# A change to a kernel

A Trainium2 kernel in Tile. Each change is traced through the code before it is run; then its result is given, and at the end why.

## The inputs

From the reference program:

~~~python
D_MODEL = 2048
BATCH = 1
SEQ = 512
DEPTH = 1
PLE_DIM = 256
RW_HEADS = 16
RW_HEAD_DIM = 64
RW_WIDTH = RW_HEADS * RW_HEAD_DIM
DECAY_LORA = 64
AAA_LORA = 64
FOX_HEADS = 16
FOX_HEAD_DIM = 64
FOX_WIDTH = FOX_HEADS * FOX_HEAD_DIM
Q_BLOCK = 128
NORM_EPS = 1e-6
GN_EPS = 64e-5
RW_COLS = 4 * RW_WIDTH + DECAY_LORA + AAA_LORA
FOX_COLS = 4 * FOX_WIDTH + FOX_HEADS
GATE_COLS = 2 * D_MODEL
N_IN = RW_COLS + FOX_COLS + GATE_COLS
kernel_name = 'hybrid_rwkv7_fox_gated_merge'
_first_inputs = setup_inputs
_narrow_inputs = setup_inputs
~~~

The reference program's inputs, by name, type and shape:

~~~text
x: float32 [1, 512, 2048]
p: float32 [1, 1, 512, 256]
norm_g: float32 [1, 2048]
w_in: float32 [1, 2048, 12432]
rw_shift_mu: float32 [1, 4224]
rw_w0: float32 [1, 1024]
rw_w_lora_up: float32 [1, 64, 1024]
rw_a0: float32 [1, 1024]
rw_a_lora_up: float32 [1, 64, 1024]
rw_k_k: float32 [1, 1024]
rw_k_a: float32 [1, 1024]
rw_r_k: float32 [1, 16, 64]
rw_ln_g: float32 [1, 1024]
rw_ln_b: float32 [1, 1024]
fox_b_f: float32 [1, 16]
w_up_rwkv: float32 [1, 1024, 2048]
w_up_fox: float32 [1, 1024, 2048]
w_out: float32 [1, 2048, 2048]
ple_proj: float32 [1, 256, 2048]
ple_gate_w: float32 [1, 2048, 2048]
ple_norm_g: float32 [1, 2048]
final_norm_g: float32 [2048]
~~~

## The kernel

This version passes the check below. Parts that the changes do not touch are left out, as marked.

~~~python
import math
from contextlib import ExitStack
import numpy as np
import concourse.bass as bass
import concourse.tile as tile
from concourse import mybir
from concourse.masks import make_identity
F32 = mybir.dt.float32
F32R = mybir.dt.float32r
AF = mybir.ActivationFunctionType
ALU = mybir.AluOpType
AX = mybir.AxisListType
PSUM = bass.MemoryType.PSUM
DRAM = bass.MemoryType.DRAM
P = 128
T = 512
D = 2048
KT = D // P
NPAIR = 8
NC = 8
C0 = math.exp(-0.5)
NORM_EPS = 1e-6
GN_EPS = 64e-5
NEG = -3.0e38
EARLY = 6
PC_NG, PC_PNG, PC_FNG = 0, 16, 32
PC_MU = 48
PC_W0, PC_A0, PC_KK, PC_KA, PC_RK = 81, 89, 97, 105, 113
PC_LNG, PC_LNB = 121, 137
PC_BF = 153
PC_N = 154
LAT = 1.0
class Tensor:
    def __init__(self, eng):
        self.eng, self.t = eng, 0.0
    def matmul(self, out, lhsT, rhs, start, stop):
        m, n = lhsT.free_size(), rhs.free_size()
        self.eng.matmul(out, lhsT, rhs, start=start, stop=stop)
        if rhs.dtype == F32R:
            self.t += max(m / 1.2, n / 2.4) + 3
        else:
            self.t += max(2 * m / 1.2, 4 * n / 2.4) + 6
    def transpose(self, out, in_, ident):
        self.eng.transpose(out, in_, ident)
        self.t += 110
class Streams:
    WAIT = "wait"
    def __init__(self, pe):
        self.pe, self.live = pe, []
    def spawn(self, gen):
        self.live.append([self.pe.t, gen])
    def drive(self, main):
        waiting = False
        while True:
# ... lines 55 to 65 left out
            try:
                waiting = next(main) == self.WAIT
            except StopIteration:
                break
        assert not self.live
def build(tc, a, out, dbg=None):
    nc = tc.nc
    ctx = ExitStack()
    dbg = dbg or {}
    v, s, g, dma = nc.vector, nc.scalar, nc.gpsimd, nc.sync
    pe = Tensor(nc.tensor)
    const = ctx.enter_context(tc.tile_pool(name="const", bufs=1))
    wp = ctx.enter_context(tc.tile_pool(name="wp", bufs=3))
    dr = ctx.enter_context(tc.tile_pool(name="dr", bufs=2, space=DRAM))
    act = ctx.enter_context(tc.tile_pool(name="act", bufs=32))
    psm = ctx.enter_context(tc.tile_pool(name="psm", bufs=2, space=PSUM))
    slabs = []
    AHEAD = 4
    made = [0]
    def plan(src, n, nk=KT, slab=8):
        ids = []
        for c in range(0, nk, slab):
            k = min(slab, nk - c)
            raw = [src[n, :, c * P : (c + k) * P], None]
            for j in range(0, k, 4):
                ids.append(len(slabs))
                slabs.append([raw, j, min(4, k - j), None])
        return ids
    def piece(i):
        while made[0] <= min(i + min(AHEAD, 1 + i), len(slabs) - 1):
            one = slabs[made[0]]
            raw, j, k, _ = one
            if raw[1] is None:
                w = raw[0].free_size()
                raw[1] = wp.tile([P, 1024], F32, tag="raw", bufs=2, name=f"raw{made[0]}")
                dma.dma_start(raw[1][:, :w], raw[0])
            n = k * P
            src = raw[1][:, j * P : j * P + n]
            hi = wp.tile([P, 512], F32R, tag="hi", bufs=5, name=f"hi{made[0]}")
            lo = wp.tile([P, 512], F32R, tag="lo", bufs=5, name=f"lo{made[0]}")
            s.copy(hi[:, :n], src)
            v.tensor_tensor(lo[:, :n], src, hi[:, :n].bitcast(F32), op=ALU.subtract)
            one[3] = (hi, lo)
            made[0] += 1
        return slabs[i][3]
    def step(ps, w, x, start, stop):
        pe.matmul(ps, w[0], x[0], start=start, stop=False)
        pe.matmul(ps, w[0], x[1], start=False, stop=False)
        pe.matmul(ps, w[1], x[0], start=False, stop=stop)
    def product(ps, ids, xs):
        n = len(xs)
        for kt in range(n):
            hi, lo = piece(ids[kt // 4])
            k = slice((kt % 4) * P, (kt % 4 + 1) * P)
            step(ps, (hi[:, k], lo[:, k]), xs[kt], kt == 0, kt == n - 1)
            yield
    def psmain(name):
        return psm.tile([P, T], F32, tag="main", name=name)
    w_lora, w_rw, w_fx, w_gate, w_up, w_out, w_pp, w_pg = [], {}, {}, {}, {}, [], [], []
    def lay_plan():
        first, second = plan(a["w_lora"], 0, slab=4), plan(a["w_mix"], 0, slab=4)
        slabs[:] = [slabs[i] for pair in zip(first, second) for i in pair]
        w_lora.extend(range(0, 8, 2))
        w_rw[0, 0] = range(1, 8, 2)
        for p in range(NPAIR):
            for i in range(4):
                if (p, i) != (0, 0):
                    w_rw[p, i] = plan(a["w_mix"], 8 * p + i)
            for i in range(4):
                w_fx[p, i] = plan(a["w_mix"], 8 * p + 4 + i)
        for n in range(KT + EARLY):
            if n < KT:
                w_gate[0, n] = plan(a["w_gate"], n)
            if n >= EARLY:
                w_up[0, n - EARLY] = plan(a["w_up_rw"], n - EARLY, 8)
        for n in range(KT):
            w_gate[1, n] = plan(a["w_gate"], KT + n)
            w_up[1, n] = plan(a["w_up_fox"], n, 8)
        for n in range(KT):
            w_out.append(plan(a["w_out"], n))
        for n in range(KT):
            if n % 4 == 0:
                w_pp.append(plan(a["w_pp"], n // 4, 8))
            w_pg.append(plan(a["w_pg"], n))
    lay_plan()
    pc = const.tile([P, PC_N], F32, name="pc")
    nc.scalar.dma_start(pc, a["pc"])
    ident = const.tile([P, P], F32, name="ident")
    make_identity(nc, ident)
    ones = const.tile([P, P], F32, name="ones")
    g.memset(ones, 1.0)
    bones = const.tile([P, P], F32, name="bones")
    g.memset(bones, 0.0)
    g.memset(bones[0:64, 0:64], 1.0)
    g.memset(bones[64:128, 64:128], 1.0)
    incl = const.tile([P, P], F32, name="incl")
    g.affine_select(out=incl, in_=ones, pattern=[[1, P]], compare_op=ALU.is_ge, fill=0.0, base=0, channel_multiplier=-1)
    sm = const.tile([P, P], F32, name="sm")
    for h in range(2):
        hs = slice(64 * h, 64 * h + 64)
        g.affine_select(out=sm[hs, 0:64], in_=ones[hs, 0:64], pattern=[[1, 64]], compare_op=ALU.is_gt, fill=0.0, base=0, channel_multiplier=-1)
        g.affine_select(out=sm[hs, 64:128], in_=ones[hs, 0:64], pattern=[[1, 64]], compare_op=ALU.is_ge, fill=0.0, base=0, channel_multiplier=-1)
    rmask = const.tile([P, NC, 64], F32, name="rmask")
    g.memset(rmask, 1.0)
    g.memset(rmask[:, :, 0:1], 0.0)
    ninit = const.tile([P, 8, 32], F32, name="ninit")
# ... lines 172 to 175 left out
    mhalf = const.tile([P, NC], F32, name="mhalf")
    g.memset(mhalf, -0.5)
    omu = const.tile([P, 33], F32, name="omu")
    v.tensor_scalar(omu, pc[:, PC_MU : PC_MU + 33], -1.0, 1.0, op0=ALU.mult, op1=ALU.add)
    hwa = const.tile([P, 16], F32, name="hwa")
    v.tensor_scalar(hwa, pc[:, PC_W0 : PC_W0 + 16], 0.5, None, op0=ALU.mult)
    omka = const.tile([P, 8], F32, name="omka")
    v.tensor_scalar(omka, pc[:, PC_KA : PC_KA + 8], -1.0, 1.0, op0=ALU.mult, op1=ALU.add)
    def rsqrt_mean(pool, ps, dst):
        m = pool.tile([P, T], F32, tag="sq", bufs=2, name="rs_m")
        y2 = pool.tile([P, T], F32, tag="sq", bufs=2, name="rs_y2")
        v.tensor_scalar(m, ps, 1.0 / D, NORM_EPS, op0=ALU.mult, op1=ALU.add)
        s.activation(dst, m, AF.Ln)
        s.activation(dst, dst, AF.Exp, scale=-0.5)
        v.tensor_tensor(y2, dst, dst, op=ALU.mult)
        v.tensor_tensor(y2, y2, m, op=ALU.mult)
        v.tensor_scalar(y2, y2, -0.5, 1.5, op0=ALU.mult, op1=ALU.add)
        v.tensor_tensor(dst, dst, y2, op=ALU.mult)
    rb = const.tile([P, T], F32, name="rb")
    la = const.tile([P, T], F32, name="la")
    lup = const.tile([P, 1024], F32, name="lup")
    cq = const.tile([P, 4, 16], F32, name="cq")
    cdr = dr.tile([16, T], F32, tag="cdr", bufs=1, name="cdr")
    ydr_rw = [dr.tile([P, T], F32, tag=f"yrw{p}", bufs=1, name=f"yrw{p}") for p in range(NPAIR)]
    ydr_fx = [dr.tile([P, T], F32, tag=f"yfx{p}", bufs=1, name=f"yfx{p}") for p in range(NPAIR)]
    sigp = ctx.enter_context(tc.tile_pool(name="sigp", bufs=2))
    mix = ExitStack()
    psx = mix.enter_context(tc.tile_pool(name="psx", bufs=1, space=PSUM))
    def shifted(pool, ps, mi, dst):
        zt = pool.tile([P, T + 1], F32, tag="zt", bufs=2, name=f"zt{mi}")
        g.memset(zt[:, 0:1], 0.0)
        v.tensor_tensor(zt[:, 1 : T + 1], ps, rb, op=ALU.mult)
        s.activation(dst, zt[:, 1 : T + 1], AF.Copy, scale=omu[:, mi : mi + 1])
        v.scalar_tensor_tensor(dst, zt[:, 0:T], pc[:, PC_MU + mi : PC_MU + mi + 1], dst, op0=ALU.mult, op1=ALU.add)
    xs = []
    small = {}
    def prelude():
        pre = ExitStack()
        xin = pre.enter_context(tc.tile_pool(name="xin", bufs=2))
        wf = xin.tile([P, 256], F32, bufs=1, name="wf")
        wfh = xin.tile([P, 256], F32R, bufs=1, name="wfh")
        wfl = xin.tile([P, 256], F32R, bufs=1, name="wfl")
# ... lines 218 to 221 left out
        acc = xin.tile([P, T], F32, bufs=1, name="acc")
        ps_l, ps_r = psmain("lora"), psmain("rw0_0")
        ps_f = psx.tile([P, T], F32, tag="A", bufs=2, name="fl")
        def load(kt):
            xt = xin.tile([P, T], F32, tag="xt", bufs=8, name=f"x{kt}")
            dma.dma_start(xt, a["xT"][kt])
            xh = act.tile([P, T], F32R, tag="b", name=f"xh{kt}")
            xl = act.tile([P, T], F32R, tag="b", name=f"xl{kt}")
# ... lines 230 to 235 left out
            else:
                sq = xin.tile([P, T], F32, tag="sq", bufs=2, name=f"sq{kt}")
                s.activation(sq, xt, AF.Square)
                g.tensor_tensor(acc, acc, sq, op=ALU.add)
        for kt in range(KT):
            while len(xs) <= min(kt + kt // 2, KT - 1):
                load(len(xs))
            if kt == 13:
                ps = psx.tile([P, T], F32, tag="A", bufs=2, name="ssq")
# ... lines 245 to 256 left out
        zf = sigp.tile([P, T], F32, tag="sg", bufs=2, name="zf")
# ... lines 258 to 261 left out
    def forget_gates():
        zf = small["zf"]
        yield 8000
        pt = psx.tile([P, 4, 16], F32, tag="A", bufs=2, name="zft")
        for i in range(4):
            pe.transpose(pt[:, i, :], zf[0:16, i * P : (i + 1) * P], ident[0:16, 0:16])
        u, e, q, w, lf = (const.tile([P, 4, 16], F32, name=f"fl_{n}") for n in "ueqwf")
        v.tensor_copy(u, pt)
        s.activation(e, u, AF.Abs)
        s.activation(e, e, AF.Exp, scale=-1.0)
        v.tensor_scalar(q, e, 2.0, None, op0=ALU.add)
        v.reciprocal(q, q)
        v.tensor_tensor(e, e, q, op=ALU.mult)
        v.tensor_tensor(q, e, e, op=ALU.mult)
        g.memset(w, 2.0 / 19)
        for n in range(17, 0, -2):
            v.tensor_tensor(w, w, q, op=ALU.mult)
            v.tensor_scalar(w, w, 2.0 / n, None, op0=ALU.add)
        v.tensor_tensor(w, w, e, op=ALU.mult)
        v.scalar_tensor_tensor(lf, u, 0.0, w, op0=ALU.min, op1=ALU.subtract)
        yield 11000
        pcq = psx.tile([P, 4, 16], F32, tag="A", bufs=2, name="pcq")
        for i in range(4):
            for j in range(i + 1):
                pe.matmul(pcq[:, i, :], incl if j == i else ones, lf[:, j, :], start=(j == 0), stop=(j == i))
        v.tensor_copy(cq, pcq)
        yield 1500
        pcr = psx.tile([16, T], F32, tag="A", bufs=2, name="pcr")
        for i in range(4):
            pe.transpose(pcr[:, i * P : (i + 1) * P], cq[:, i, :], ident)
        cr = sigp.tile([P, T], F32, tag="sg", bufs=2, name="cr")
        v.tensor_copy(cr[0:16], pcr)
        dma.dma_start(cdr, cr[0:16])
    def b2(name):
        return big.tile([P, T], F32, tag="b2", bufs=10, name=name)
    def b4(shape, name):
        return big.tile(shape, F32, tag="b4", bufs=8, name=name)
    def psa(shape, name):
        return psx.tile(shape, F32, tag="A", bufs=2, name=name)
    def c3(t):
        return t.rearrange("p (c t) -> p c t", t=64)
    def rw_mixer(p, r, k, vv, gg):
        col = lambda base: pc[:, base + p : base + p + 1]
        sg = b2(f"sg{p}")
        s.activation(sg, gg, AF.Tanh, scale=0.5)
        v.scalar_tensor_tensor(sg, sg, 1.0, gg, op0=ALU.add, op1=ALU.mult)
# ... lines 308 to 316 left out
        pw = big.tile([P, NC, 65], F32, tag="pw", bufs=1, name=f"pw{p}")
        g.memset(pw[:, :, 0:1], 1.0)
        s.activation(pw[:, :, 1:65], c3(lcs), AF.Exp, scale=-C0)
        s.activation(lcs, lcs, AF.Exp, scale=C0)
        ip = lcs
        pcs = big.tile([64, 2, NC, 1], F32, tag="pcs", bufs=2, name=f"pcs{p}")
# ... lines 323 to 326 left out
        s.activation(kr, k, AF.Copy, scale=col(PC_KK))
# ... lines 328 to 330 left out
        for c in range(NC):
            pe.matmul(pn[:, :, c], kr2[:, c * 64 : c * 64 + 64], bones[:, 0:128:64], start=True, stop=True)
        ns2 = big.tile([64, 2, NC, 1], F32, tag="ns2", bufs=2, name=f"ns2{p}")
        n2 = ns2.rearrange("p h c o -> p h (c o)")
# ... lines 335 to 344 left out
        v.tensor_tensor(bk[:, :, 0:64], c3(kr), c3(ip), op=ALU.mult)
        v.tensor_scalar(aa, aa, col(PC_KA), omka[:, p : p + 1], op0=ALU.mult, op1=ALU.add)
        v.tensor_tensor(k, k, aa, op=ALU.mult)
        v.tensor_tensor(bk[:, :, 64:128], c3(k), c3(ip), op=ALU.mult)
        v.scalar_tensor_tensor(r, r, col(PC_RK), k, op0=ALU.mult, op1=ALU.mult)
        yield 6000
        ps = psa([P, T], f"bo{p}")
        pe.matmul(ps, bones, r, start=True, stop=True)
        bv = b2(f"bv{p}")
        v.tensor_tensor(bv, ps, vv, op=ALU.mult)
        xst = b4([P, 2, NC, 64], f"xst{p}")
        xut = b4([P, 2, NC, 64], f"xut{p}")
        ps = psa([P, 4, 2, 64], f"vt{p}")
        for j in range(4):
            pe.transpose(ps[:, j], vv[:, j * P : (j + 1) * P], ident)
        for par in range(2):
            for dst in (xst, xut):
                s.copy(dst[64:128, :, par:NC:2, :].rearrange("p h j t -> p j h t"), ps[64 * par : 64 * par + 64])
        g.memset(xst[0:64, :, 0, :], 0.0)
        bkt = b4([P, NC, P], f"bkt{p}")
        for q in range(2):
            yield 1500
            ps = psa([P, 4, P], f"bkt{p}_{q}")
            for j in range(4):
                pe.transpose(ps[:, j], bk[:, 4 * q + j, :], ident)
            s.copy(bkt[:, 4 * q : 4 * q + 4, :], ps)
        ff = big.tile([P, 2, NC, P], F32, tag="ff", bufs=1, name=f"ff{p}")
        lt = b4([64, 2 * NC, 64], f"lt{p}")
        arb = b4([64, 2 * NC, 64], f"arb{p}")
        for h in range(2):
            hs = slice(64 * h, 64 * h + 64)
            s.copy(ff[0:64, h], ar[hs])
            for q in range(2):
                yield 1500
                ps = psa([P, 4, P], f"g{p}_{h}{q}")
                for j in range(4):
                    c = 4 * q + j
                    pe.matmul(ps[:, j], bk[hs, c, :], ar[hs, c, :], start=True, stop=True)
                cs = slice(8 * h + 4 * q, 8 * h + 4 * q + 4)
                v.tensor_tensor(lt[:, cs], ps[0:64, :, 0:64], ms[:, cs], op=ALU.mult)
                v.tensor_tensor(arb[:, cs], ps[0:64, :, 64:128],
# ... lines 386 to 388 left out
        ldr = dr.tile([32, 32, 32], F32, tag="ldr", name=f"ldr{p}")
        mdr = dr.tile([32, 32, 32], F32, tag="mdr", name=f"mdr{p}")
        for b in range(2):
            bs = slice(32 * b, 32 * b + 32)
            dma.dma_start(ldr[16 * b : 16 * b + 16].rearrange("c i t -> i c t"), lt[bs, :, bs])
        lr = b4([P, 32, 32], f"lr{p}")
        dma.dma_start(lr, ldr.unsqueeze(0).to_broadcast([4, 32, 32, 32]).rearrange("g q i t -> g q (i t)"))
        nn = big.tile([P, 8, 32], F32, tag="nn", bufs=1, name=f"nn{p}")
        tp = big.tile([P, 8, 32], F32, tag="tp", bufs=1, name=f"tp{p}")
        v.tensor_copy(nn, ninit)
        for j in range(31):
            m = 31 - j
            v.tensor_tensor(tp[:, :, 0:m], nn[:, :, j : j + 1].to_broadcast([P, 8, m]),
                            lr[:, j : j + 1, j + 1 : 32].to_broadcast([P, 8, m]), op=ALU.mult)
            v.tensor_tensor(nn[:, :, j + 1 : 32], nn[:, :, j + 1 : 32], tp[:, :, 0:m], op=ALU.add)
        dma.dma_start(mdr.rearrange("q (g r) t -> g q (r t)", r=8), nn.rearrange("p r t -> p (r t)"))
        mt = b4([64, 2 * NC, 64], f"mt{p}")
        g.memset(mt[32:64, :, 0:32], 0.0)
        for b in range(2):
            bs = slice(32 * b, 32 * b + 32)
            dma.dma_start(mt[bs, :, bs], mdr[16 * b : 16 * b + 16].rearrange("c i t -> i c t"))
        x3 = big.tile([64, 16, 32], F32, tag="x3", bufs=1, name=f"x3{p}")
        v.transpose(x3[0:32], mt[0:32, :, 0:32])
        yield 42000
        ps = psa([64, 16, 32], f"x3{p}")
        for i in range(16):
            pe.matmul(ps[32:64, i], lt[0:32, i, 32:64], x3[0:32, i, :], start=True, stop=True)
        s.copy(x3[32:64], ps[32:64])
        yield 1200
        ps = psa([32, 16, 32], f"x4{p}")
        for i in range(16):
            pe.matmul(ps[:, i], x3[32:64, i], mt[32:64, i, 32:64], start=True, stop=True)
        v.tensor_copy(mt[0:32, :, 32:64], ps)
        yield 1500
        py = psx.tile([P, NC, 64], F32, tag="Y", bufs=1, name=f"py{p}")
        for c in range(NC):
            pr = psx.tile([64, 2, 64], F32, tag="S", bufs=1, name=f"pr{p}_{c}")
            for h in range(2):
                pe.matmul(pr[:, h], ff[:, h, c, 0:64], xst[:, h, c, :], start=True, stop=True)
            for h in range(2):
                pe.matmul(py[64 * h : 64 * h + 64, c], ff[:, h, c, 64:128], xst[:, h, c, :], start=True, stop=False)
            rs = big.tile([64, 2, 64], F32, tag="rs", bufs=1, name=f"rs{p}_{c}")
            s.copy(rs, pr)
            yield 700
            pu = psx.tile([64, 2, 64], F32, tag="S", bufs=1, name=f"pu{p}_{c}")
            for h in range(2):
                pe.matmul(pu[:, h], mt[:, 8 * h + c, :], rs[:, h], start=True, stop=True)
            v.tensor_tensor(xut[0:64, :, c, :], pu, ns2[:, :, c, :].to_broadcast([64, 2, 64]), op=ALU.mult)
            yield 700
            for h in range(2):
                pe.matmul(py[64 * h : 64 * h + 64, c], arb[:, 8 * h + c, :], xut[0:64, h, c, :], start=False, stop=True)
            if c == NC - 1:
                break
            pS = psx.tile([64, 2, 64], F32, tag="S", bufs=1, name=f"ps{p}_{c}")
            for h in range(2):
                pe.matmul(pS[:, h], bkt[:, c, 64 * h : 64 * h + 64], xut[:, h, c, :], start=True, stop=True)
            st = big.tile([64, 2, 64], F32, tag="st", bufs=1, name=f"st{p}_{c}")
            v.tensor_tensor(st, pS, xst[0:64, :, c, :], op=ALU.add)
            v.tensor_tensor(xst[0:64, :, c + 1, :], st, pcs[:, :, c, :].to_broadcast([64, 2, 64]), op=ALU.mult)
            yield 1000
        mean = big.tile([P, NC, 1], F32, tag="mean", bufs=1, name=f"mean{p}")
        var = big.tile([P, NC], F32, tag="var", bufs=1, name=f"var{p}")
        rst = big.tile([P, NC, 1], F32, tag="rst", bufs=1, name=f"rst{p}")
        nt = big.tile([P, NC], F32, tag="nt", bufs=1, name=f"nt{p}")
        m1 = mean.rearrange("p c o -> p (c o)")
        r1 = rst.rearrange("p c o -> p (c o)")
        v.tensor_reduce(m1, py, axis=AX.X, op=ALU.add)
        v.tensor_scalar(m1, m1, 1.0 / 64, None, op0=ALU.mult)
        yc, sq = b2(f"yc{p}"), b2(f"ysq{p}")
        v.tensor_tensor(c3(yc), py, mean.to_broadcast([P, NC, 64]), op=ALU.subtract)
        s.activation(sq, yc, AF.Square)
        v.tensor_reduce(var, c3(sq), axis=AX.X, op=ALU.add)
        v.tensor_scalar(var, var, 1.0 / 64, GN_EPS, op0=ALU.mult, op1=ALU.add)
        g.tensor_tensor(r1, var, mhalf, op=ALU.pow)
        v.tensor_tensor(nt, r1, r1, op=ALU.mult)
        v.tensor_tensor(nt, nt, var, op=ALU.mult)
        v.tensor_scalar(nt, nt, -0.5, 1.5, op0=ALU.mult, op1=ALU.add)
        v.tensor_tensor(r1, r1, nt, op=ALU.mult)
        v.tensor_tensor(c3(yc), c3(yc), rst.to_broadcast([P, NC, 64]), op=ALU.mult)
        yield 8000
        ps = psa([P, 4, 2, 64], f"yt{p}")
# ... lines 470 to 479 left out
        v.scalar_tensor_tensor(yt, yt, 0.5, sg, op0=ALU.mult, op1=ALU.mult)
        dma.dma_start(ydr_rw[p], yt)
    def f2(name, bufs=None):
        return big.tile([P, T], F32, tag="f2", bufs=7, name=name)
    def psf(shape, name):
        return psx.tile(shape, F32, tag="F", bufs=1, name=name)
    def fox_mixer(p, q, k, vv, gg):
        sg = f2(f"fsg{p}")
        s.activation(sg, gg, AF.Tanh)
        v.scalar_tensor_tensor(sg, sg, 1.0, gg, op0=ALU.add, op1=ALU.mult)
        vt = f2(f"fvt{p}").rearrange("p (j d) -> p j d", d=P)
        yield 1000
        ps = psf([P, 4, P], f"fvt{p}")
# ... lines 493 to 495 left out
        po = psx.tile([P, T], F32, tag="O", bufs=1, name=f"po{p}")
        for h in range(2):
            hd = 2 * p + h
            hs = slice(64 * h, 64 * h + 64)
            cb = big.tile([P, T], F32, tag="cb", bufs=1, name=f"cb{hd}")
            dma.dma_start(cb, cdr[hd : hd + 1, :].to_broadcast([P, T]))
            yield 4000
            for i in range(4):
                n = (i + 1) * P
                dd = big.tile([P, T], F32, tag="dd", bufs=2, name=f"dd{hd}_{i}")
                g.tensor_scalar(dd[:, :n], cb[:, :n], -1.0, cq[:, i, hd : hd + 1], op0=ALU.mult, op1=ALU.add)
                g.affine_select(out=dd[:, n - P : n], in_=dd[:, n - P : n], pattern=[[-1, P]], compare_op=ALU.is_ge,
                                fill=NEG, base=0, channel_multiplier=1)
                nm = big.tile([P, 2], F32, tag="nm", bufs=4, name=f"nm{hd}_{i}")
                yield 1000
                lg = psf([P, T], f"lg{hd}_{i}")
                pe.matmul(lg[:, :n], q[hs, i * P : n], k[hs, 0:n], start=True, stop=True)
                v.tensor_tensor_reduce(dd[:, :n], lg[:, :n], dd[:, :n], -1.0, 3.4e38, op0=ALU.add, op1=ALU.min,
                                       accum_out=nm[:, 0:1])
                s.activation(dd[:, :n], dd[:, :n], AF.Exp, scale=-1.0, bias=nm[:, 0:1], accum_out=nm[:, 1:2])
                v.reciprocal(nm[:, 1:2], nm[:, 1:2])
                v.tensor_scalar(dd[:, :n], dd[:, :n], nm[:, 1:2], None, op0=ALU.mult)
                yield 2500
                ps = psf([P, 4, P], f"pT{hd}_{i}")
                for j in range(i + 1):
                    pe.transpose(ps[:, j], dd[:, j * P : (j + 1) * P], ident)
                pt = big.tile([P, 4, P], F32, tag="pt", bufs=2, name=f"pt{hd}_{i}")
                s.copy(pt[:, 0 : i + 1], ps[:, 0 : i + 1])
                yield 900
                for j in range(i + 1):
                    pe.matmul(po[hs, i * P : n], vt[:, j, hs], pt[:, j], start=(j == 0), stop=(j == i))
        y = f2(f"fy{p}")
        v.tensor_tensor(y, po, sg, op=ALU.mult)
        dma.dma_start(ydr_fx[p], y)
    def split(pool, src, name):
        hi = pool.tile([P, T], F32R, tag="b", name=f"{name}h")
        lo = pool.tile([P, T], F32R, tag="b", name=f"{name}l")
        s.copy(hi, src)
        v.tensor_tensor(lo, src, hi.bitcast(F32), op=ALU.subtract)
        return hi, lo
    def main():
        nonlocal big
        yield from prelude()
        big = mix.enter_context(tc.tile_pool(name="big", bufs=2))
        streams.spawn(forget_gates())
        for p in range(NPAIR):
            zs = []
# ... lines 543 to 553 left out
            for i in range(4):
# ... lines 555 to 561 left out
                zs.append(z)
            streams.spawn(fox_mixer(p, *zs))
        def gate(half, n, pool, tag, bufs):
            ps = psmain(f"gate{half}_{n}")
            yield from product(ps, w_gate[half, n], xs)
            sg = pool.tile([P, T], F32, tag=tag, bufs=bufs, name=f"gsg{half}_{n}")
            v.tensor_tensor(sg, ps, rb, op=ALU.mult)
            s.activation(sg, sg, AF.Sigmoid)
            sgs[half, n] = sg
        sgs, sdr = {}, []
        for n in range(EARLY):
            yield from gate(0, n, sigp, "sg", 2)
            sdr.append(dr.tile([P, T], F32, tag=f"sdr{n}", bufs=1, name=f"sdr{n}"))
            dma.dma_start(sdr[n], sgs[0, n])
        yield Streams.WAIT
        mix.close()
        if "y_rw" in dbg:
            for p in range(NPAIR):
                dma.dma_start(dbg["y_rw"][p], ydr_rw[p])
                dma.dma_start(dbg["y_fox"][p], ydr_fx[p])
        late = ctx.enter_context(tc.tile_pool(name="late", bufs=40))
        pss = ctx.enter_context(tc.tile_pool(name="pss", bufs=2, space=PSUM))
        def branch(half, ydr):
            ys = []
            for p in range(NPAIR):
                yt = late.tile([P, T], F32, tag="yin", bufs=2, name=f"yin{half}_{p}")
                dma.dma_start(yt, ydr[p])
                ys.append(split(late, yt, f"y{half}_{p}"))
            return ys
        merged = []
        ys = branch(0, ydr_rw)
        for n in range(EARLY, KT + EARLY):
            if n < KT:
                yield from gate(0, n, late, "b", 40)
            m = n - EARLY
            ps = psmain(f"up0_{m}")
            yield from product(ps, w_up[0, m], ys)
            if m < EARLY:
                sg = sigp.tile([P, T], F32, tag="sg", bufs=2, name=f"sgb{m}")
                dma.dma_start(sg, sdr[m])
            else:
                sg = sgs[0, m]
            mm = late.tile([P, T], F32, tag="b", name=f"m{m}")
            v.tensor_tensor(mm, ps, sg, op=ALU.mult)
            merged.append(mm)
        ys = branch(1, ydr_fx)
        ms = []
        for n in range(KT):
            yield from gate(1, n, sigp, "sg", 2)
            ps = psmain(f"up1_{n}")
            yield from product(ps, w_up[1, n], ys)
            sg = sgs[1, n]
            v.tensor_tensor(sg, ps, sg, op=ALU.mult)
            v.tensor_tensor(merged[n], merged[n], sg, op=ALU.add)
        if "merged" in dbg:
            for n in range(KT):
                dma.dma_start(dbg["merged"][n], merged[n])
        for n in range(KT):
            ms.append(split(act, merged[n], f"mg{n}"))
        x2d = [dr.tile([P, T], F32, tag=f"x2d{n}", bufs=1, name=f"x2d{n}") for n in range(KT)]
        acc = late.tile([P, T], F32, tag="acc", bufs=1, name="acc2")
        x3s, xg, pin = [], [], []
        def square_sum(acc, x, n):
            if n == 0:
                s.activation(acc, x, AF.Square)
                return
            sq = late.tile([P, T], F32, tag="sq", bufs=2, name=f"sq_{n}")
            s.activation(sq, x, AF.Square)
            g.tensor_tensor(acc, acc, sq, op=ALU.add)
        for n in range(KT):
            ps = psmain(f"wo{n}")
            yield from product(ps, w_out[n], ms)
            xr = late.tile([P, T], F32, tag="yin", bufs=2, name=f"xr{n}")
            dma.dma_start(xr, a["xT"][n])
            x2 = late.tile([P, T], F32, tag="b", name=f"x2_{n}")
            v.tensor_tensor(x2, ps, xr, op=ALU.add)
            gcol = pc[:, PC_PNG + n : PC_PNG + n + 1]
            hi = late.tile([P, T], F32R, tag="b", name=f"x2h{n}")
            lo = late.tile([P, T], F32R, tag="b", name=f"x2l{n}")
            s.activation(hi, x2, AF.Copy, scale=gcol)
            v.scalar_tensor_tensor(lo, x2, gcol, hi.bitcast(F32), op0=ALU.mult, op1=ALU.subtract)
            xg.append((hi, lo))
            square_sum(acc, x2, n)
            dma.dma_start(x2d[n], x2)
            if n == KT - 4:
                for i in range(2):
                    pr = late.tile([P, T], F32, tag="yin", bufs=2, name=f"pin{i}")
                    dma.dma_start(pr, a["pT"][i])
                    pin.append(split(late, pr, f"pin{i}"))
        def embedding(n):
            pp = pss.tile([P, T], F32, tag="s", name=f"pp{n}")
            hi, lo = piece(w_pp[n // 4][n % 4 // 2])
            for i in range(2):
                c = slice((n % 2 * 2 + i) * P, (n % 2 * 2 + i + 1) * P)
                step(pp, (hi[:, c], lo[:, c]), pin[i], i == 0, i == 1)
            return pp
        root = late.tile([P, 3, 4], F32, tag="root", bufs=1, name="root")
        g.memset(root, 1.0)
        rb2 = late.tile([P, T], F32, tag="rbx", bufs=1, name="rb2")
        acc3 = late.tile([P, T], F32, tag="acc3", bufs=1, name="acc3")
        pps = []
        for n in range(KT):
            x3 = act.tile([P, T], F32, tag="b", name=f"x3_{n}")
            dma.dma_start(x3, x2d[n])
            if n % 2 == 0:
                pps += [embedding(n), embedding(n + 1)]
            ps = psmain(f"pg{n}")
            yield from product(ps, w_pg[n], xg)
            if n == 0:
                pq = pss.tile([P, T], F32, tag="q", bufs=1, name="ssq2")
                pe.matmul(pq, ones, acc, start=True, stop=True)
                rsqrt_mean(late, pq, rb2)
            sg = sigp.tile([P, T], F32, tag="sg", bufs=2, name=f"psg{n}")
            v.tensor_tensor(sg, ps, rb2, op=ALU.mult)
            s.activation(sg, sg, AF.Sigmoid)
            if n == KT - 1:
                s.activation(root[:, 0, 0:1], root[:, 0, 0:1], AF.Ln)
            v.tensor_tensor(sg, pps[n], sg, op=ALU.mult)
            v.tensor_tensor(x3, x3, sg, op=ALU.add)
            if n < KT - 1:
                square_sum(acc3, x3, n)
            else:
                sq = late.tile([P, T], F32, tag="sq", bufs=2, name="sq_last")
                s.activation(sq, x3, AF.Square)
            s.activation(x3, x3, AF.Copy, scale=pc[:, PC_FNG + n : PC_FNG + n + 1])
            x3s.append(x3)
        pq = pss.tile([P, 2, 4], F32, tag="q", bufs=1, name="ssq3")
        for j, x in enumerate((acc3, sq)):
            for i in range(4):
                pe.matmul(pq[:, j, i : i + 1], x[:, i * P : (i + 1) * P], ones[:, 0:1], start=True, stop=True)
        m, r, w = root[:, 0], root[:, 1], root[:, 2]
        v.tensor_scalar(m, pq[:, 0], 1.0 / D, NORM_EPS, op0=ALU.mult, op1=ALU.add)
        v.scalar_tensor_tensor(m, pq[:, 1], 1.0 / D, m, op0=ALU.mult, op1=ALU.add)
        s.activation(r, m, AF.Ln)
        s.activation(r, r, AF.Exp, scale=-0.5)
        v.tensor_tensor(w, r, r, op=ALU.mult)
        v.tensor_tensor(w, w, m, op=ALU.mult)
        v.tensor_scalar(w, w, -0.5, 1.5, op0=ALU.mult, op1=ALU.add)
        v.tensor_tensor(r, r, w, op=ALU.mult)
        dg = late.tile([P, 4, P], F32, tag="rbx", bufs=1, name="dg")
        pb = pss.tile([P, 4, P], F32, tag="q", bufs=1, name="pb")
        for i in range(4):
            v.tensor_scalar(dg[:, i], ident, r[:, i : i + 1], None, op0=ALU.mult)
            pe.matmul(pb[:, i], ones, dg[:, i], start=True, stop=True)
        rb3 = late.tile([P, T], F32, tag="yin", bufs=2, name="rb3")
        s.copy(rb3, pb.rearrange("p i t -> p (i t)"))
        for n in range(KT):
            (g if n % 3 == 1 else v).tensor_tensor(x3s[n], x3s[n], rb3, op=ALU.mult)
            dma.dma_start(out[n], x3s[n])
        yield
    big = None
    streams = Streams(pe)
    with tc.manual_schedule(engines={mybir.EngineType.PE}):
        streams.drive(main())
    ctx.close()
def _tiles(w):
    k, n = w.shape
    return np.ascontiguousarray(w.reshape(k // P, P, n // P, P).transpose(2, 1, 0, 3)).reshape(n // P, P, k)
def _cols(x):
    return np.asarray(x).reshape(-1, P).T
def layout(i):
    f = {k: np.asarray(x) for k, x in i.items()}
# ... lines 724 to 726 left out
    for p in range(NPAIR):
        mix += [rw[:, j * 1024 + p * P : j * 1024 + (p + 1) * P] for j in range(4)]
        mix += [fx[:, j * 1024 + p * P : j * 1024 + (p + 1) * P] for j in range(4)]
    pc = np.zeros((P, PC_N), np.float32)
    def put(c, x):
        x = _cols(x)
        pc[:, c : c + x.shape[1]] = x
# ... lines 734 to 756 left out
        "w_pg": _tiles(f["ple_gate_w"][0]),
        "w_pp": _tiles(f["ple_proj"][0]).reshape(4, 4, P, 2 * P).transpose(0, 2, 1, 3).reshape(4, P, 8 * P),
    }
def kernel(**inputs):
# ... lines 761 to 764 left out
    for name, x in layout(inputs).items():
        x = np.ascontiguousarray(x)
        arrays[f"in_{name}"] = x
        aps[name] = nc.dram_tensor(f"in_{name}", x.shape, mybir.dt.from_np(x.dtype), kind="ExternalInput").ap()
    out = nc.dram_tensor("out_T", (KT, P, T), F32, kind="ExternalOutput").ap()
# ... lines 770 to 775 left out
~~~

## The check

Each version is built for the chip and then run in the instruction-level simulator with its race detector on. The run must end, and the outputs must be finite and agree with the reference within bounds. A version can fail by a data race, a semaphore race, a deadlock, NaN or inf, wrong values, a read of memory that it has not written, or a refusal by the build. The simulator fills memory that was never written with NaN and refuses most reads of bytes that still belong to an earlier tile. Tile gives a tile its slot at its first write; tiles of one tag take their slots in the order in which the code first writes them, while other ready work may be reordered; a deadlock over slots is found when the kernel is built. The race detector takes semaphore waits and drains, with what follows from them, as order. Queue order serves between TensorE's matmuls and transposes, except in the row-tile case below; on another engine it does not order a compute instruction's write after an earlier compute instruction's read, whatever the distance. It also counts as data races, when nothing orders them, two engines on one PSUM bank and 32-partition quadrant, reads included; two matmuls from different row tiles of one tiling mode into one bank and quadrant; and two Pool instructions in which different Q7 cores both read or both write the same 16 partitions, the cores being counted from each operand's start partition. A wait on an engine's compute instruction covers its earlier compute instructions. Most reads of SBUF or PSUM bytes last written under another tensor's name are refused, padding included.

## Change 1, to the kernel above

~~~diff
--- before.py
+++ after.py
@@ -22,6 +22,7 @@
 NORM_EPS = 1e-6
 GN_EPS = 64e-5
 NEG = -3.0e38
+LAST = 3
 EARLY = 6
 PC_NG, PC_PNG, PC_FNG = 0, 16, 32
 PC_MU = 48
@@ -112,8 +113,10 @@
         pe.matmul(ps, w[0], x[0], start=start, stop=False)
         pe.matmul(ps, w[0], x[1], start=False, stop=False)
         pe.matmul(ps, w[1], x[0], start=False, stop=stop)
-    def product(ps, ids, xs):
+    def product(ps, ids, xs, ts=slice(0, T)):
         n = len(xs)
+        if ts != slice(0, T):
+            xs = [(x[0][:, ts], x[1][:, ts]) for x in xs]
         for kt in range(n):
             hi, lo = piece(ids[kt // 4])
             k = slice((kt % 4) * P, (kt % 4 + 1) * P)
@@ -146,7 +149,11 @@
         for n in range(KT):
             if n % 4 == 0:
                 w_pp.append(plan(a["w_pp"], n // 4, 8))
-            w_pg.append(plan(a["w_pg"], n))
+            if n < KT - LAST:
+                w_pg.append(plan(a["w_pg"], n))
+        for half in range(2):
+            for n in range(KT - LAST, KT):
+                w_pg.append(plan(a["w_pg"], n))
     lay_plan()
     pc = const.tile([P, PC_N], F32, name="pc")
     nc.scalar.dma_start(pc, a["pc"])
@@ -279,7 +286,7 @@
             v.tensor_scalar(w, w, 2.0 / n, None, op0=ALU.add)
         v.tensor_tensor(w, w, e, op=ALU.mult)
         v.scalar_tensor_tensor(lf, u, 0.0, w, op0=ALU.min, op1=ALU.subtract)
-        yield 11000
+        yield 12000
         pcq = psx.tile([P, 4, 16], F32, tag="A", bufs=2, name="pcq")
         for i in range(4):
             for j in range(i + 1):
@@ -347,7 +354,7 @@
         v.tensor_tensor(k, k, aa, op=ALU.mult)
         v.tensor_tensor(bk[:, :, 64:128], c3(k), c3(ip), op=ALU.mult)
         v.scalar_tensor_tensor(r, r, col(PC_RK), k, op0=ALU.mult, op1=ALU.mult)
-        yield 6000
+        yield 9000
         ps = psa([P, T], f"bo{p}")
         pe.matmul(ps, bones, r, start=True, stop=True)
         bv = b2(f"bv{p}")
@@ -396,7 +403,10 @@
         nn = big.tile([P, 8, 32], F32, tag="nn", bufs=1, name=f"nn{p}")
         tp = big.tile([P, 8, 32], F32, tag="tp", bufs=1, name=f"tp{p}")
         v.tensor_copy(nn, ninit)
+        yield 12000
         for j in range(31):
+            if j % 4 == 3:
+                yield 1800
             m = 31 - j
             v.tensor_tensor(tp[:, :, 0:m], nn[:, :, j : j + 1].to_broadcast([P, 8, m]),
                             lr[:, j : j + 1, j + 1 : 32].to_broadcast([P, 8, m]), op=ALU.mult)
@@ -409,7 +419,7 @@
             dma.dma_start(mt[bs, :, bs], mdr[16 * b : 16 * b + 16].rearrange("c i t -> i c t"))
         x3 = big.tile([64, 16, 32], F32, tag="x3", bufs=1, name=f"x3{p}")
         v.transpose(x3[0:32], mt[0:32, :, 0:32])
-        yield 42000
+        yield 8500
         ps = psa([64, 16, 32], f"x3{p}")
         for i in range(16):
             pe.matmul(ps[32:64, i], lt[0:32, i, 32:64], x3[0:32, i, :], start=True, stop=True)
@@ -429,12 +439,12 @@
                 pe.matmul(py[64 * h : 64 * h + 64, c], ff[:, h, c, 64:128], xst[:, h, c, :], start=True, stop=False)
             rs = big.tile([64, 2, 64], F32, tag="rs", bufs=1, name=f"rs{p}_{c}")
             s.copy(rs, pr)
-            yield 700
+            yield 900
             pu = psx.tile([64, 2, 64], F32, tag="S", bufs=1, name=f"pu{p}_{c}")
             for h in range(2):
                 pe.matmul(pu[:, h], mt[:, 8 * h + c, :], rs[:, h], start=True, stop=True)
             v.tensor_tensor(xut[0:64, :, c, :], pu, ns2[:, :, c, :].to_broadcast([64, 2, 64]), op=ALU.mult)
-            yield 700
+            yield 900
             for h in range(2):
                 pe.matmul(py[64 * h : 64 * h + 64, c], arb[:, 8 * h + c, :], xut[0:64, h, c, :], start=False, stop=True)
             if c == NC - 1:
@@ -445,7 +455,7 @@
             st = big.tile([64, 2, 64], F32, tag="st", bufs=1, name=f"st{p}_{c}")
             v.tensor_tensor(st, pS, xst[0:64, :, c, :], op=ALU.add)
             v.tensor_tensor(xst[0:64, :, c + 1, :], st, pcs[:, :, c, :].to_broadcast([64, 2, 64]), op=ALU.mult)
-            yield 1000
+            yield 1300
         mean = big.tile([P, NC, 1], F32, tag="mean", bufs=1, name=f"mean{p}")
         var = big.tile([P, NC], F32, tag="var", bufs=1, name=f"var{p}")
         rst = big.tile([P, NC, 1], F32, tag="rst", bufs=1, name=f"rst{p}")
@@ -515,13 +525,13 @@
                 s.activation(dd[:, :n], dd[:, :n], AF.Exp, scale=-1.0, bias=nm[:, 0:1], accum_out=nm[:, 1:2])
                 v.reciprocal(nm[:, 1:2], nm[:, 1:2])
                 v.tensor_scalar(dd[:, :n], dd[:, :n], nm[:, 1:2], None, op0=ALU.mult)
-                yield 2500
+                yield 4500
                 ps = psf([P, 4, P], f"pT{hd}_{i}")
                 for j in range(i + 1):
                     pe.transpose(ps[:, j], dd[:, j * P : (j + 1) * P], ident)
                 pt = big.tile([P, 4, P], F32, tag="pt", bufs=2, name=f"pt{hd}_{i}")
                 s.copy(pt[:, 0 : i + 1], ps[:, 0 : i + 1])
-                yield 900
+                yield 1100
                 for j in range(i + 1):
                     pe.matmul(po[hs, i * P : n], vt[:, j, hs], pt[:, j], start=(j == 0), stop=(j == i))
         y = f2(f"fy{p}")
@@ -579,7 +589,7 @@
             for p in range(NPAIR):
                 dma.dma_start(dbg["y_rw"][p], ydr_rw[p])
                 dma.dma_start(dbg["y_fox"][p], ydr_fx[p])
-        late = ctx.enter_context(tc.tile_pool(name="late", bufs=40))
+        late = ctx.enter_context(tc.tile_pool(name="late", bufs=39))
         pss = ctx.enter_context(tc.tile_pool(name="pss", bufs=2, space=PSUM))
         def branch(half, ydr):
             ys = []
@@ -589,13 +599,13 @@
                 ys.append(split(late, yt, f"y{half}_{p}"))
             return ys
         merged = []
-        ys = branch(0, ydr_rw)
+        y0 = branch(0, ydr_rw)
         for n in range(EARLY, KT + EARLY):
             if n < KT:
-                yield from gate(0, n, late, "b", 40)
+                yield from gate(0, n, late, "b", 39)
             m = n - EARLY
             ps = psmain(f"up0_{m}")
-            yield from product(ps, w_up[0, m], ys)
+            yield from product(ps, w_up[0, m], y0)
             if m < EARLY:
                 sg = sigp.tile([P, T], F32, tag="sg", bufs=2, name=f"sgb{m}")
                 dma.dma_start(sg, sdr[m])
@@ -604,12 +614,12 @@
             mm = late.tile([P, T], F32, tag="b", name=f"m{m}")
             v.tensor_tensor(mm, ps, sg, op=ALU.mult)
             merged.append(mm)
-        ys = branch(1, ydr_fx)
         ms = []
+        y1 = branch(1, ydr_fx)
         for n in range(KT):
             yield from gate(1, n, sigp, "sg", 2)
             ps = psmain(f"up1_{n}")
-            yield from product(ps, w_up[1, n], ys)
+            yield from product(ps, w_up[1, n], y1)
             sg = sgs[1, n]
             v.tensor_tensor(sg, ps, sg, op=ALU.mult)
             v.tensor_tensor(merged[n], merged[n], sg, op=ALU.add)
@@ -620,7 +630,7 @@
             ms.append(split(act, merged[n], f"mg{n}"))
         x2d = [dr.tile([P, T], F32, tag=f"x2d{n}", bufs=1, name=f"x2d{n}") for n in range(KT)]
         acc = late.tile([P, T], F32, tag="acc", bufs=1, name="acc2")
-        x3s, xg, pin = [], [], []
+        xg, pin = [], []
         def square_sum(acc, x, n):
             if n == 0:
                 s.activation(acc, x, AF.Square)
@@ -649,7 +659,7 @@
                     dma.dma_start(pr, a["pT"][i])
                     pin.append(split(late, pr, f"pin{i}"))
         def embedding(n):
-            pp = pss.tile([P, T], F32, tag="s", name=f"pp{n}")
+            pp = pss.tile([P, T], F32, tag="s", bufs=5, name=f"pp{n}")
             hi, lo = piece(w_pp[n // 4][n % 4 // 2])
             for i in range(2):
                 c = slice((n % 2 * 2 + i) * P, (n % 2 * 2 + i + 1) * P)
@@ -658,57 +668,79 @@
         root = late.tile([P, 3, 4], F32, tag="root", bufs=1, name="root")
         g.memset(root, 1.0)
         rb2 = late.tile([P, T], F32, tag="rbx", bufs=1, name="rb2")
-        acc3 = late.tile([P, T], F32, tag="acc3", bufs=1, name="acc3")
-        pps = []
+        acc3 = late.tile([P, T], F32, tag="acc", bufs=1, name="acc3")
+        accs = [acc3[:, 0:256], acc3[:, 256:512]]
+        x3s, pps = [], []
         for n in range(KT):
-            x3 = act.tile([P, T], F32, tag="b", name=f"x3_{n}")
-            dma.dma_start(x3, x2d[n])
-            if n % 2 == 0:
-                pps += [embedding(n), embedding(n + 1)]
-            ps = psmain(f"pg{n}")
-            yield from product(ps, w_pg[n], xg)
+            x3s.append(act.tile([P, T], F32, tag="b", name=f"x3_{n}"))
+            dma.dma_start(x3s[n], x2d[n])
+        def square_half(h, x, n):
+            sq = accs[h]
+            if n > 0:
+                sq = late.tile([P, 256], F32, tag="sq3", bufs=3, name=f"sq3_{n}_{h}")
+            s.activation(sq, x, AF.Square)
+            if 0 < n < KT - 1:
+                g.tensor_tensor(accs[h], accs[h], sq, op=ALU.add)
+            return sq
+        def ple(n, ids, ts):
+            w = ts.stop - ts.start
+            ps = psmain(f"pg{n}_{ts.start}")
+            yield from product(ps[:, :w], ids, xg, ts)
+            sg = sigp.tile([P, T], F32, tag="sg", bufs=2, name=f"psg{n}_{ts.start}")
+            x = x3s[n][:, ts]
+            v.tensor_tensor(sg[:, :w], ps[:, :w], rb2[:, ts], op=ALU.mult)
+            s.activation(sg[:, :w], sg[:, :w], AF.Sigmoid)
+            if n == KT - 1:
+                s.activation(root[:, 0, 0:1], root[:, 0, 0:1], AF.Ln)
+            v.tensor_tensor(sg[:, :w], pps[n][:, ts], sg[:, :w], op=ALU.mult)
+            v.tensor_tensor(x, x, sg[:, :w], op=ALU.add)
+            for h in range(2):
+                if ts.start <= 256 * h < ts.stop:
+                    small["sq", h] = square_half(h, x3s[n][:, 256 * h : 256 * h + 256], n)
+            s.activation(x, x, AF.Copy, scale=pc[:, PC_FNG + n : PC_FNG + n + 1])
+        def final(h):
+            pq = pss.tile([P, 2, 2], F32, tag="q", bufs=1, name=f"ssq3{h}")
+            for j, x in enumerate((accs[h], small["sq", h])):
+                for i in range(2):
+                    pe.matmul(pq[:, j, i : i + 1], x[:, i * P : (i + 1) * P], ones[:, 0:1], start=True, stop=True)
+            m, r, w = (root[:, i, 2 * h : 2 * h + 2] for i in range(3))
+            v.tensor_scalar(m, pq[:, 0], 1.0 / D, NORM_EPS, op0=ALU.mult, op1=ALU.add)
+            v.scalar_tensor_tensor(m, pq[:, 1], 1.0 / D, m, op0=ALU.mult, op1=ALU.add)
+            s.activation(r, m, AF.Ln)
+            s.activation(r, r, AF.Exp, scale=-0.5)
+            v.tensor_tensor(w, r, r, op=ALU.mult)
+            v.tensor_tensor(w, w, m, op=ALU.mult)
+            v.tensor_scalar(w, w, -0.5, 1.5, op0=ALU.mult, op1=ALU.add)
+            v.tensor_tensor(r, r, w, op=ALU.mult)
+            dg = late.tile([P, 2, P], F32, tag="dg", bufs=1, name=f"dg{h}")
+            for i in range(2):
+                v.tensor_scalar(dg[:, i], ident, r[:, i : i + 1], None, op0=ALU.mult)
+            yield 5000
+            pb = pss.tile([P, 2, P], F32, tag="q", bufs=1, name=f"pb{h}")
+            for i in range(2):
+                pe.matmul(pb[:, i], ones, dg[:, i], start=True, stop=True)
+            rb3 = late.tile([P, T], F32, tag="yin", bufs=2, name=f"rb3{h}")[:, 0:256]
+            s.copy(rb3, pb.rearrange("p i t -> p (i t)"))
+            for n in range(KT):
+                x = x3s[n][:, 256 * h : 256 * h + 256]
+                (g if n % 3 == 1 else v).tensor_tensor(x, x, rb3, op=ALU.mult)
+                dma.dma_start(out[n, :, 256 * h : 256 * h + 256], x)
+        def last_norm(h):
+            yield 3000 if h == 0 else 0
+            yield from final(h)
+        for n in range(KT - LAST):
+            if n % 4 == 0:
+                pps += [embedding(n + i) for i in range(4)]
+            yield from ple(n, w_pg[n], slice(0, T))
             if n == 0:
                 pq = pss.tile([P, T], F32, tag="q", bufs=1, name="ssq2")
                 pe.matmul(pq, ones, acc, start=True, stop=True)
                 rsqrt_mean(late, pq, rb2)
-            sg = sigp.tile([P, T], F32, tag="sg", bufs=2, name=f"psg{n}")
-            v.tensor_tensor(sg, ps, rb2, op=ALU.mult)
-            s.activation(sg, sg, AF.Sigmoid)
-            if n == KT - 1:
-                s.activation(root[:, 0, 0:1], root[:, 0, 0:1], AF.Ln)
-            v.tensor_tensor(sg, pps[n], sg, op=ALU.mult)
-            v.tensor_tensor(x3, x3, sg, op=ALU.add)
-            if n < KT - 1:
-                square_sum(acc3, x3, n)
-            else:
-                sq = late.tile([P, T], F32, tag="sq", bufs=2, name="sq_last")
-                s.activation(sq, x3, AF.Square)
-            s.activation(x3, x3, AF.Copy, scale=pc[:, PC_FNG + n : PC_FNG + n + 1])
-            x3s.append(x3)
-        pq = pss.tile([P, 2, 4], F32, tag="q", bufs=1, name="ssq3")
-        for j, x in enumerate((acc3, sq)):
-            for i in range(4):
-                pe.matmul(pq[:, j, i : i + 1], x[:, i * P : (i + 1) * P], ones[:, 0:1], start=True, stop=True)
-        m, r, w = root[:, 0], root[:, 1], root[:, 2]
-        v.tensor_scalar(m, pq[:, 0], 1.0 / D, NORM_EPS, op0=ALU.mult, op1=ALU.add)
-        v.scalar_tensor_tensor(m, pq[:, 1], 1.0 / D, m, op0=ALU.mult, op1=ALU.add)
-        s.activation(r, m, AF.Ln)
-        s.activation(r, r, AF.Exp, scale=-0.5)
-        v.tensor_tensor(w, r, r, op=ALU.mult)
-        v.tensor_tensor(w, w, m, op=ALU.mult)
-        v.tensor_scalar(w, w, -0.5, 1.5, op0=ALU.mult, op1=ALU.add)
-        v.tensor_tensor(r, r, w, op=ALU.mult)
-        dg = late.tile([P, 4, P], F32, tag="rbx", bufs=1, name="dg")
-        pb = pss.tile([P, 4, P], F32, tag="q", bufs=1, name="pb")
-        for i in range(4):
-            v.tensor_scalar(dg[:, i], ident, r[:, i : i + 1], None, op0=ALU.mult)
-            pe.matmul(pb[:, i], ones, dg[:, i], start=True, stop=True)
-        rb3 = late.tile([P, T], F32, tag="yin", bufs=2, name="rb3")
-        s.copy(rb3, pb.rearrange("p i t -> p (i t)"))
-        for n in range(KT):
-            (g if n % 3 == 1 else v).tensor_tensor(x3s[n], x3s[n], rb3, op=ALU.mult)
-            dma.dma_start(out[n], x3s[n])
-        yield
+        for h in range(2):
+            for i in range(LAST):
+                yield from ple(KT - LAST + i, w_pg[KT - LAST + h * LAST + i], slice(256 * h, 256 * h + 256))
+            streams.spawn(last_norm(h))
+        yield Streams.WAIT
     big = None
     streams = Streams(pe)
     with tc.manual_schedule(engines={mybir.EngineType.PE}):
~~~

### Trace

1. Hunks in order.
- `LAST = 3`: new constant.
- `product` gains `ts` and slices both halves of each `xs` pair by columns.
- `lay_plan`: `w_pg` gets 13 whole entries, then tiles 13..15 planned twice.
- `forget_gates`, `rw_mixer`, `fox_mixer`: yield values change; new yields before and inside the 31-step loop on `nn`, `tp`, `lr`.
- `late` pool and gate tag "b": 40 to 39 slots.
- `ys` renamed `y0`, `y1`.
- `x3s` declared later.
- `pp` (PSUM tag "s"): 2 to 5 slots.
- `acc3` moves to tag "acc" (bufs=1), shared with `acc2`, viewed as `accs[0]`, `accs[1]`.
- All `x3s` loads are hoisted (act tag "b").
- New `square_half` (tag "sq3"), `ple`, `final` (tags "q", "dg", "yin"), `last_norm`.
- New main loop: four embeddings per group, then `ple`, then the `rb2` block; the last three tiles run in halves.

2. Who writes `rb2` before its first read? Before the change the order at n = 0 was `product`, then `rsqrt_mean(late, pq, rb2)`, then `v.tensor_tensor(sg, ps, rb2, op=ALU.mult)`. After the change the loop reads:
`yield from ple(n, w_pg[n], slice(0, T))`
`if n == 0:` ... `rsqrt_mean(late, pq, rb2)`.
`yield from` runs the whole of `ple(0, ...)` first. Inside it stands `v.tensor_tensor(sg[:, :w], ps[:, :w], rb2[:, ts], op=ALU.mult)`, with `ts` = 0:512. The first write to `rb2` is `s.activation(dst, m, AF.Ln)` in `rsqrt_mean`, which is traced after `ple(0)` returns. Between `rb2 = late.tile(... tag="rbx" ...)` and that read no printed line writes `rb2`. `g.memset(root, 1.0)` writes `root` only, and `dg` now has its own tag. At n = 0, all 128 × 512 values of `rb2` are read unwritten. From n = 1 on the read follows the write. The fault depends on program order alone, so it holds on every schedule. How the builder handles a tile whose first access is a read, the Trainium skill does not say. If the kernel runs, the bytes belong to no write under the name `rb2`. The `late` pool opens after `mix.close()`, so its space may still carry `big` tiles' bytes.

3. Do `acc2` and `acc3` fit one slot? `acc2` holds tag "acc" until its last read, `pe.matmul(pq, ones, acc, start=True, stop=True)` for `ssq2`. `acc3` is first written in `ple(0)` through `square_half(0, ..., 0)`: `sq = accs[h]`, then `s.activation(sq, x, AF.Square)`. That write is traced before the `ssq2` matmul, so it has to wait for a later instruction. A cycle needs the `ssq2` matmul to depend on it. TensorE order under `manual_schedule` is embeddings 0..3, `pg0`, `ssq2`. The matmul needs `ones`, `acc2` and the free tag "q" slot. The embeddings and `pg0` need weight pieces, `xg` and `pin`. `piece` prefetches up to four pieces ahead, and its `s.copy` and `v.tensor_tensor` for `pg0` are traced before the Square. Only TensorE is hand-ordered, so ScalarE can do other ready work while the Square waits. The matmul therefore reaches `acc2`, releases it, and the Square proceeds. No cycle follows from the printed lines.

4. A consequence for step 2. The read of `rb2` precedes its writes in trace order, so Tile orders `s.activation(dst, m, AF.Ln)` after that read. `m` comes from `ssq2`, and the read depends only on `pg0` and an "sg" slot. No cycle arises, and the write cannot slip ahead of the read to repair it.

5. PSUM banks. `psm` tag "main" takes 2 banks of [128, 512] fp32. `psx` is closed by `mix.close()`. `pss` takes 5 for "s" and 1 for "q". The total is 2 + 5 + 1 = 8, and the Trainium skill, page "PSUM — Partial Sum Buffer", gives 8 banks per partition, so it fits exactly. Slots of "s": n = 0 writes pp0..3 (4 live). n = 4 writes pp4..7 after `ple(3)` has read pp3. n = 12 writes pp12..15; pp13..15 stay live through both halves, with no later request. At most 4 of 5 are needed.

6. Weight plan against use order. `plan(a["w_pp"], n // 4, 8)` gives two pieces per group, placed before `w_pg[n]` at n = 0, 4, 8, 12. `embedding(n)` uses piece `n % 4 // 2`: 0, 0, 1, 1. Both are now consumed before `pg` of the group, which matches plan order. `w_pg` indices are 0..12, then 13, 14, 15 for h = 0 and 16, 17, 18 for h = 1. The call `w_pg[KT - LAST + h * LAST + i]` gives 13 + i and 16 + i, each planned from tile 13 + i. With tags "hi"/"lo" at 5 slots, the current piece plus four ahead makes 5. On `embedding(1)` piece 0 is reused with no new prefetch, so the count holds.

7. Slots of late "b" at 39. In the `w_out` loop `xg` grows to 32 tiles and `pin` adds 4 at n = 12. One `x2` is transient. `merged` is released by the splits into `act`. The peak is 32 + 4 + 1 = 37. In the first branch, `y0` holds 16. Gate tiles for m ≥ 6 live from n = m to n = m + 6, at most 7. At n = 15: 16 + `merged` 0..9 (10) + gates 9..15 (7) = 33. At the end `merged` is 16; `y1` takes 16 more as `y0` is released, giving 32. All counts stay under 39.

8. Hoisted `x3s` loads. Act "b" has 32 slots, all held by `ms` (16 pairs) until `wo15` reads them. Each load waits for a release by `wo15` and for its `x2d[n]` store, both traced earlier. The later weight DMAs on the same queue are needed only by matmuls after `wo15` or were issued before. Sixteen tiles then fit.

9. SBUF in `late`, per partition: minus 2 KiB ("b"), minus 2 KiB ("acc3" tag gone), plus 3 KiB ("sq3", 3 × 1 KiB), plus 1 KiB ("dg"). The net change is zero.

10. Halves. For n = 13, 14 `square_half` adds into `accs[h]`. For n = 15 it returns `sq` unsummed, stored in `small["sq", h]`. `final(0)` is delayed by 3000 while `ple(13)`, h = 1, proceeds. "sq3" requests after the held tile are at most three with three slots, and the reading matmuls should be traced long before the third; `drive` is partly left out. `final` uses `root` columns 2h..2h+1. The dummy `Ln` on `root[:, 0, 0:1]` at h = 1 overwrites column 0 of `m` for h = 0; if traced after `final(0)` has used `m` it is harmless, and the first part of `final` has no yield inside it. Tag "q" runs `ssq30`, `pb0`, `ssq31`, `pb1` provided `pb0` is traced before h = 1 ends, 8000 units against three half products.

11. Changed yields in the mixers. They move the interleaving of streams and so can move the order of first writes in tags "A", "b2", "f2". Data dependencies stay with Tile. The new yields inside the 31-step loop hold `nn`, `tp`, `lr` longer, as `yield 42000` held other tiles before. Whether a slot cycle results depends on `drive` and on left-out lines of the spawn loop.

12. Weighing. The read of `rb2` in `ple(0)` before any write is certain on every schedule. The shared "acc" slot (step 3) and the mixer reordering (step 11) are possible build-time deadlocks, not shown by the printed lines. The forecast is a failure at `v.tensor_tensor(sg[:, :w], ps[:, :w], rb2[:, ts], op=ALU.mult)` for n = 0, as a read of memory not written under that name.

Verdict before the run: it reads memory that it has not written, or goes out of bounds (chance of passing: 2 in 100).

### Result

The version read memory that it had not written, or went out of bounds.

~~~text
RuntimeError: Attempt to read data for sbuf tensor rb2_14881 (id: 2320) accessed memory that's potentially conflicting with
  - dd15_3_10165 (line 515, 
~~~

## Trying a fix

Step 2 found this fault: the refused tile `rb2_14881` (id 2320) is its `rb2`. `dd15_3_10165`, to which line 515 belongs before the message is cut, is an earlier `big` tile. The `rb2` block has to stand inside `ple`, after `product`, which also keeps `acc2` read first.

~~~diff
--- before.py
+++ after.py
@@ -687,4 +687,8 @@
             ps = psmain(f"pg{n}_{ts.start}")
             yield from product(ps[:, :w], ids, xg, ts)
+            if n == 0:
+                pq = pss.tile([P, T], F32, tag="q", bufs=1, name="ssq2")
+                pe.matmul(pq, ones, acc, start=True, stop=True)
+                rsqrt_mean(late, pq, rb2)
             sg = sigp.tile([P, T], F32, tag="sg", bufs=2, name=f"psg{n}_{ts.start}")
             x = x3s[n][:, ts]
@@ -733,8 +737,4 @@
                 pps += [embedding(n + i) for i in range(4)]
             yield from ple(n, w_pg[n], slice(0, T))
-            if n == 0:
-                pq = pss.tile([P, T], F32, tag="q", bufs=1, name="ssq2")
-                pe.matmul(pq, ones, acc, start=True, stop=True)
-                rsqrt_mean(late, pq, rb2)
         for h in range(2):
             for i in range(LAST):
~~~

At n = 0 `rsqrt_mean` now writes all of `rb2` before the multiply reads it, as in the passing kernel, and the `ssq2` matmul reads `acc2` before the Square takes its slot for `acc3`. No tile is added. The build got past slot allocation before; what remains is a later fault that the refusal hid, in the halves or in `final`, whose counts in steps 5 to 10 hold on the printed lines. Chance of passing: 87 in 100.

The patched version passed the check.

The run confirms the cause: with the `ssq2` matmul and `rsqrt_mean` ahead of the multiply, the refusal is gone and no second fault shows (the patched version was not run on a chip). The patch cures the fault and gives up nothing of the change. A block before the loop would serve too. In the forecast, "hold on the printed lines" says too much: step 10 also rests on left-out lines of `drive`.

## Why change 1 failed

The rule is the check's: most reads of bytes that still belong to an earlier tile are refused, this one among them. Before the change, the `if n == 0:` block stood between `product` and the first read of `rb2`, and protected it.

A chip would be harmed too (not run): stale bytes would scale the gate of tile 0, and `x3s[0]` feeds `accs` and so the final norm of every output tile.

The trace in hindsight. Step 2 decided it, and its remark that `late` may still carry `big` bytes holds as well.

Settled doubts: the message comes from the run, so the build accepted a tile whose first access is a read, and found no slot cycle from tag "acc" (step 3) or the mixer yields (step 11). The patched version keeps those yields and the shared tag, but there the `ssq2` matmul reads `acc2` before `acc3` is first written.

Steps 10 and 11 rested on left-out lines, among them those of `drive`. Step 3's reordering of ScalarE work is what the check allows in saying that other ready work may be reordered. Step 4 is borne out in that the refused read met bytes not yet written under the name `rb2`, so the `Ln` write had not gone ahead of it.

To carry over. When a loop body is folded into a helper called with `yield from`, check each one-time block such as `if n == 0:` that stood in its middle. A tile that the block writes must still be written, in trace order, before the helper's first read of it.
